# Two-layer gated transformer: token mixing, then attention with sinks

A Trainium2 kernel in Tile, and a series of changes to it. Each change is traced through the code, then its result is given.

A token-mixing layer comes first, and an attention layer over 64 heads in groups of eight follows; its weights stream from DRAM through three `raw` slots and are split into high and low F32R halves by Scalar and Vector. In attention, `units()` lists the projection work ("q", the gate "z", the output "o"), `w_cast` and `w_low` prepare weights ahead, and `emit_unit` issues the matmuls of one unit. A 64-step loop interleaves these units with scores, softmax and, every eight steps, `stage_o` and `emit_y`. It runs under `tc.manual_schedule(engines=engines)`, so PE, Vector and Scalar issue in the order in which the code emits their instructions; the Trainium skill's PSUM page states that the Scalar and Vector queues are strict FIFO and that matmuls start and complete in program order. All accumulators share eight `ps` slots, and Tile supplies the semaphores and slot waits.

## The inputs

The reference program's inputs, by name, type and shape:

~~~text
x: float32 [1, 256, 2048]
c: float32 [1, 2048]
ctx: float32 [1, 256, 2048]
c_ctx: float32 [2048]
norm_g: float32 [2, 2048]
ada_w: float32 [2, 2048, 6144]
ada_b: float32 [2, 6144]
w_out: float32 [2, 4096, 2048]
fnet_w_in: float32 [1, 2048, 8192]
fnet_w_mix: float32 [1, 16, 256, 256]
attn_w_in: float32 [1, 2048, 9216]
attn_sink: float32 [1, 64]
gmlp_w_in: float32 [0, 2048, 12288]
gmlp_w_s: float32 [0, 16, 128, 128]
gmlp_b_s: float32 [0, 16, 128]
gmlp_ln_g: float32 [0, 4096]
gmlp_ln_b: float32 [0, 4096]
final_g: float32 [2048]
~~~

## The kernel

This version passes the check below. Parts that the changes do not touch are left out, as marked.

~~~python
from contextlib import ExitStack, nullcontext
import numpy as np
import concourse.bass as bass
import concourse.tile as tile
from concourse import mybir
from concourse._compat import with_exitstack
from concourse.masks import make_identity
F32 = mybir.dt.float32
F32R = mybir.dt.float32r
AF = mybir.ActivationFunctionType
ALU = mybir.AluOpType
AX = mybir.AxisListType
P = 128
D = 2048
KT = D // P
DB = 4096
NB = DB // P
N = 256
G = 16
GD = 256
NE = 6
EPS = 1e-6
@with_exitstack
def tile_dit(ctx: ExitStack, tc: tile.TileContext, a: dict, out: bass.AP):
    nc = tc.nc
    V, S, PE, GP = nc.vector, nc.scalar, nc.tensor, nc.gpsimd
    const = ctx.enter_context(tc.tile_pool(name="const", bufs=1))
    rawp = ctx.enter_context(tc.tile_pool(name="raw", bufs=3))
    wsp = ctx.enter_context(tc.tile_pool(name="ws", bufs=6))
    actp = ctx.enter_context(tc.tile_pool(name="act", bufs=20))
    pp = ctx.enter_context(tc.tile_pool(name="ps", bufs=8, space=bass.MemoryType.PSUM))
    dram = ctx.enter_context(tc.tile_pool(name="dram", bufs=1, space=bass.MemoryType.DRAM))
    def psum():
        return pp.tile([P, 512], F32, tag="ps", name="ps")
    def raw(src, q=None):
        t = rawp.tile([P, D], F32, tag="raw", name="raw")
        n = src.shape[-1]
        last_dma[0] = (q or nc.sync).dma_start(t[:, :n], src).ins
        return t
    last_dma = [None]
    def act(dt=F32):
        return actp.tile([P, 512], dt, tag="act", name="act")
    def cload(name, shape, q=None, pool=const):
        t = pool.tile(shape, F32, tag=name, name=name)
        (q or nc.gpsimd).dma_start(t, a[name])
        return t
    def split(h, l, src):
        S.copy(h, src)
        V.tensor_tensor(l, src, h.bitcast(F32), op=ALU.subtract)
    def ws(name, dt=F32):
        return wsp.tile([P, 1024], dt, tag="ws", name=name)
    def half_split(t, i):
        h, l = ws("wh", F32R), ws("wl", F32R)
        cast[0] = S.copy(h, t[:, i * 1024 : (i + 1) * 1024]).ins
        V.tensor_tensor(l, t[:, i * 1024 : (i + 1) * 1024], h.bitcast(F32), op=ALU.subtract)
        return h, l
    cast = [None]
    def ws_split(t):
        return [half_split(t, i) for i in range(2)]
    def mm3(o, wh, wl, xh, xl, start, stop):
        PE.matmul(o, wh, xh, start=start, stop=False)
        PE.matmul(o, wh, xl, start=False, stop=False)
        return PE.matmul(o, wl, xh, start=False, stop=stop).ins
    epsd = const.tile([P, 1], F32, name="epsd")
# ... lines 65 to 74 left out
    ident = const.tile([P, P], F32, name="ident")
    make_identity(nc, ident)
    ones = const.tile([P, 1], F32, name="ones")
    GP.memset(ones, 1.0)
    mhalf = const.tile([P, 4], F32, name="mhalf")
    GP.memset(mhalf, -0.5)
    def bcast_rows(r4, dst):
        o = psum()
        for t in range(4):
            PE.matmul(o[:, t * P : (t + 1) * P], r4[:, t : t + 1].broadcast_to([P, P]), ident, start=True, stop=True)
        S.copy(dst, o)
    gs0 = const.tile([P, KT, 2], F32, name="gs0")
    sh0 = const.tile([P, KT, 2], F32, name="sh0")
    gt0 = const.tile([P, KT, 2], F32, name="gt0")
    gs1 = const.tile([P, KT, 2], F32, name="gs1")
    sh1 = const.tile([P, KT, 2], F32, name="sh1")
    gt1 = const.tile([P, KT, 1], F32, name="gt1")
# ... lines 92 to 95 left out
    root_set = const.tile([P, 1], F32, name="root_set")
    S.activation(root_set, epsd, AF.Sqrt)
    sel = const.tile([P, 2], F32, name="sel")
    V.tensor_reduce(sel, ident.rearrange("p (c s) -> p s c", s=32)[:, 0:2, :], axis=AX.X, op=ALU.add)
    def load_uh(g, kh, ld=raw):
        v = ld(a["wu"][g, kh])[:, : 8 * 2 * 127].rearrange("p (k s c) -> p k s c", k=8, s=2)
        m = wsp.tile([P, 8, 127], F32, tag="ws", name="wm")
        V.tensor_tensor(m, v[:, :, 0, :], v[:, :, 1, :], op=ALU.subtract)
        V.tensor_tensor(v[:, :, 0, :], v[:, :, 0, :], v[:, :, 1, :], op=ALU.add)
        return v[:, :, 0, :], m
    def wf(name, dt=F32):
        return wfp.tile([P, 1024], dt, tag="wf", name=name)
    def split_uh(v, m, nms=("m", "p")):
        fl = {}
        for nm, t in [(nm, {"m": m, "p": v}[nm]) for nm in nms]:
            l, h = (wf(f"w{nm}{x}", F32R)[:, : 8 * 127].rearrange("p (k c) -> p k c", k=8) for x in "lh")
            split(h, l, t)
            fl[nm] = (h, l)
        return fl
    def raw_u(src):
        ucnt[0] += 1
        if ucnt[0] % 4:
            return raw(src)
        t = rawu.tile([P, D], F32, tag="rawu", name="rawu")
        nc.sync.dma_start(t[:, : src.shape[-1]], src)
        return t
    ucnt = [0]
    def load_u(g):
        return [split_uh(*f) for f in [load_uh(g, kh, raw_u) for kh in range(2)]]
    lay0 = ctx.enter_context(ExitStack())
    adap = lay0.enter_context(tc.tile_pool(name="ada", bufs=1))
    hxp = lay0.enter_context(tc.tile_pool(name="hx", bufs=14))
    c32 = adap.tile([P, KT, 32], F32, name="c32")
# ... lines 129 to 131 left out
    def hxt(dt=F32):
        return hxp.tile([P, 512], dt, tag="hx", name="hx")
    def h_tile(k):
        return hxt(F32R) if k in outer else act(F32R)
    r_bc = adap.tile([P, 512], F32, name="r_bc")
# ... lines 137 to 140 left out
    sx = sta.enter_context(tc.tile_pool(name="sx", reuse_waits="tile", bufs=1))
    zd = [dram.tile([P, 512], F32, name=f"zd{b}") for b in range(NE)]
    wu0 = []
    with tc.tile_pool(name="st", reuse_waits="tile", bufs=1, side="right") as st, ExitStack() as sts:
        dm = sx.tile([P, 2, N], F32, name="dm")
        ss = st.tile([P, 4, 4], F32, name="ss")
        rr = st.tile([P, 4], F32, name="rr")
        f0 = st.tile([P, KT, 2], F32, name="f0")
        sh16 = st.tile([P, KT, 2], F32, name="sh16")
# ... lines 150 to 152 left out
        def raw_st(src):
            n = ring[0] % ring[1]
            ring[0] += 1
            if n < 3:
                t = rawp.tile([P, D], F32, tag="raw", name="raw")
            elif n < 5:
                t = st.tile([P, D], F32, tag="raw2", name="raw2", bufs=2)
            else:
                t = r3[0].tile([P, D], F32, tag="raw3", name="raw3")
            load(t[:, : src.shape[-1]], src)
            return t
        def load(dst, src):
            with tc.issue_after(last_dma[0]) if last_dma[0] else nullcontext():
                last_dma[0] = nc.sync.dma_start(dst, src).ins
        extp = []
        def ext(dt=F32):
            return extp[0].tile([P, 512], dt, tag="ext", name="ext")
# ... lines 170 to 174 left out
        def ada_load(n):
            i, which, kg = strips[n]
            adat[n] = raw_st(a["awp"][which, i, kg])
        for t in range(4):
            xn.append(sx.tile([P, D], F32, tag="xn", name="xn", bufs=4))
# ... lines 180 to 186 left out
        def pinned():
            return tc.issue_after(pe_end[0]) if pe_end[0] else nullcontext()
        def square(t, n=2, b=0):
            w = 2048 // n
            for c, f in enumerate((S, V)):
                dump = wsp.tile([P, 1024], F32, tag="ws", name="dump")[:, 0:w]
# ... lines 193 to 198 left out
        def norm(s, between=lambda: None, under=lambda: None):
            q = slice(2 * s, 2 * s + 2)
            s2 = st.tile([P, 2], F32, name=f"s2{s}")
            with tc.issue_after(rend[0]) if s else nullcontext():
                V.tensor_reduce(s2, ss[:, q, 0 : 2 if s else 4], axis=AX.X, op=ALU.add)
            v, r, t = (st.tile([P, 2], F32, name=f"r{n}{s}") for n in "vrt")
            chain = root(r, v, t, s2, None, between)[1]
            dh = sx.tile([P, 2, N], F32R, name=f"dh{s}")
            dl = sx.tile([P, 2, N], F32R, name=f"dl{s}")
# ... lines 208 to 217 left out
        def xsplit(t, c):
            h, l = (sx.tile([P, 512], F32R, tag=f"xs{j}", name=f"xs{j}", bufs=4) for j in range(2))
            split(h, l, xn[t][:, c * 512 : (c + 1) * 512])
            xs[t, c] = (h, l)
# ... lines 222 to 233 left out
        def turn_x(s, kps):
            o = {kp: psum() for kp in kps}
            for tt in range(2):
                for kp in kps:
                    for kk in range(2):
                        pe_end[0] = PE.transpose(o[kp][:, kk * N + tt * P : kk * N + (tt + 1) * P], xn[2 * s + tt][:, (2 * kp + kk) * P : (2 * kp + kk + 1) * P], ident).ins
            return o
        def copy_x(s, kp, o):
            xT[kp][s] = hxt() if kp < 4 else act()
            if kp % 2:
                S.copy(xT[kp][s], o)
            else:
                V.tensor_copy(xT[kp][s], o)
        def x_load(kp):
            t = xT[kp][1] = hxt()
            load(t.rearrange("p (k n) -> p k n", k=2), a["xT"][:, 2 * kp : 2 * kp + 2, N : 2 * N])
# ... lines 250 to 264 left out
        def rows_of(which):
            r = st.tile([P, 512], F32, tag="rows", name="rows")
            S.copy(r, oa.pop(which))
            return r
        def turn():
# ... lines 270 to 276 left out
            mod = st.tile([P, 4, 2], F32, tag="mod", name="mod")
# ... lines 278 to 284 left out
        def z_load(i):
            if i:
                t = [wf("wr"), wf("wr"), (ws if i == 2 else wf)("wr")]
            else:
                t = [sx.tile([P, D], F32, tag="xn", name="xn", bufs=4) for _ in range(2)]
# ... lines 290 to 294 left out
        def z_split(i, t):
            h, l = ((wf if i % 2 else ws)(n, F32R) for n in ("wh", "wl"))
            split(h, l, t)
            return h, l
# ... lines 299 to 320 left out
        def z_step(k, bs=range(NE)):
            if not zo:
                zo.extend(psum() for _ in range(NE))
            with pinned():
                for b in bs:
                    pe_end[0] = mm3(zo[b], *zw[k][b], *zx[k], k == 0, k == KT - 1)
            if NE - 1 in bs:
                zx.pop(k)
        def hx_prep(k):
# ... lines 330 to 336 left out
            h, l = (x.rearrange("p (s j) -> p s j", s=2) for x in (h, l))
            with tc.issue_after(z_l[min(k + 1, k // 4 * 4 + 3)]):
                for s in range(2):
                    V.scalar_tensor_tensor(f0[:, k, s : s + 1], rawx[i][s][:, kk * N : kk * N + 1], gs0[:, k, s : s + 1], sh16[:, k, s : s + 1], op0=ALU.mult, op1=ALU.add)
                V.tensor_copy(h[:, :, 0], f0[:, k, :])
                V.tensor_tensor(l[:, :, 0], f0[:, k, :], h[:, :, 0].bitcast(F32), op=ALU.subtract)
            hx.append((h, l))
        early, late = range(NE // 2), range(NE // 2, NE)
        square(0, 4, 0)
        square(0, 4, 2)
# ... lines 347 to 408 left out
        wfp = us.enter_context(tc.tile_pool(name="wfp", reuse_waits="tile", bufs=8))
        extp.append(sts.enter_context(tc.tile_pool(name="extp", reuse_waits="tile", bufs=10, side="right")))
        r3.append(sts.enter_context(tc.tile_pool(name="raw3", reuse_waits="tile", bufs=1, side="right")))
        ub = us.enter_context(tc.tile_pool(name="ub", reuse_waits="tile", bufs=1))
        ch = ub.tile([P, 4, P], F32R, name="ch")
        cl = ub.tile([P, 4, P], F32R, name="cl")
        ring[:] = 0, 6
        for i in range(4):
            for j in range(4):
                k = 4 * i + j
                if j == 0:
                    for m in range(4):
                        if k + m:
                            z_x(k + m)
                if i == 3 and j == 2:
                    with tc.issue_after(z_l[k + 1]):
                        wur = [load_uh(0, kh, raw_st) for kh in range(2)]
                hx_prep(k)
                z_step(k, early)
                if rows and j % 2:
                    turn()
                z_step(k, late)
                if k < 11:
                    ada(10 + 2 * k, 11 + 2 * k)
                if j == 1 and i < 3:
                    wr = z_load(i + 1)
                    for m in range(2):
                        x_load(2 * i + 2 + m)
                if i == 2 and j == 2:
                    cst = wsp.tile([P, 4, P], F32, tag="ws", name="cst")
# ... lines 439 to 450 left out
    uc = us.enter_context(tc.tile_pool(name="uc", reuse_waits="tile", bufs=2, side="right"))
    mk = cload("mk", [96, G], pool=adap)
    wsr = wsp.tile([P, 512], F32, tag="ws", name="wsr")
# ... lines 454 to 459 left out
    ua = us.enter_context(tc.tile_pool(name="ua", reuse_waits="tile", bufs=2))
    def load_m(g):
        m = uc.tile([P, 2, GD], F32, tag="m", name="m", bufs=1) if g else wsp.tile([P, 2, GD], F32, tag="ws", name="m")
        (nc.scalar if g else nc.gpsimd).dma_start(m, a["wm"][g])
        mt = wsp.tile([P, 2, GD], F32, tag="ws", name="mt")
        lr = uc.tile([P, 2, GD], F32R, tag="ml", name="ml")
        mh = uc.tile([P, 2, GD], F32R, tag="mh", name="mh")
# ... lines 467 to 477 left out
        pqh = ua.tile([P, 512], F32R, tag="pqh", name="pqh")
        pql = ua.tile([P, 512], F32R, tag="pql", name="pql")
        split(pqh, pql, o)
        sp = ua.tile([96, GD], F32R, tag="sp", name="sp")
# ... lines 482 to 485 left out
    fd = [dram.tile([P, 512], F32, name=f"fd{b}") for b in range(NB)]
    rawu = us.enter_context(tc.tile_pool(name="rawu", reuse_waits="tile", bufs=1))
    up = us.enter_context(tc.tile_pool(name="up", reuse_waits="tile", bufs=2))
    asp = up.tile([96, 2, 130], F32R, name="asp", bufs=1)
    for g in range(G):
        w = load_u(g) if g else wu0
        if g == 0:
            am = []
            for i in range(2):
                mh = up.tile([P, 2, P], F32R, name=f"mh{i}", bufs=1)
                ml = up.tile([P, 2, P], F32R, name=f"ml{i}", bufs=1)
# ... lines 497 to 517 left out
        if g == 0:
            o2 = psum()[0:64, 0:260].rearrange("p (s j) -> p s j", s=2)
            for k in range(KT):
                for x_ in hx[k]:
                    sp_end = PE.matmul(o2, sphl[k // 8][:, k % 8], x_[:, :, 0:130], start=k == 0 and x_ is hx[k][0], stop=k == KT - 1 and x_ is hx[k][1]).ins
            osl = up.tile([32, 2, 130], F32, name="osl", bufs=1)
            S.copy(osl, o2[32:64])
            osp = up.tile([32, 2, 130], F32, name="osp", bufs=1)
# ... lines 526 to 537 left out
        ph = up.tile([127, 2, 130], F32R, tag="aph", name="aph")
        pl = up.tile([127, 2, 130], F32R, tag="apl", name="apl")
        split(ph, pl, oa["p"])
        def mix(g=g, mh=mh, ml=ml, ph=ph, pl=pl, pqh=pqh, pql=pql, sp=sp):
            for db in range(2):
# ... lines 543 to 551 left out
                gsb = up.tile([P, 2, P], F32, tag="gsb", name="gsb")
                S.copy(gsb, gv)
                ft = up.tile([P, 2, N], F32, tag="ft", name="ft")
# ... lines 555 to 561 left out
    def ada_done(i):
        layer, which, dst = ((0, 2, gt0), (1, 1, gs1), (1, 0, sh1), (1, 2, gt1))[i]
        ns = dst.shape[-1]
        V.tensor_tensor(dst, acc[:, i, 0, :, 0:ns], acc[:, i, 1, :, 0:ns], op=ALU.add)
        V.tensor_tensor(dst, dst, adab[:, layer, which, :, 0:ns], op=ALU.add)
        if (layer, which) == (1, 1):
            V.scalar_tensor_tensor(dst, dst, 1.0, ng[:, 1], op0=ALU.add, op1=ALU.mult)
    def ada_jobs():
        for pieces in ((0,), (1, 2, 3)):
            for kh in range(2):
                cb = adat.tile([P, 2, 1024], F32, tag="cb", name="cb")
# ... lines 573 to 576 left out
                for i in pieces:
                    for fg in range(8):
                        w = raw(a["adw"][i, kh, fg])
                        for f in range(2):
                            wf = w[:, f * 1024 : (f + 1) * 1024]
                            for s in range(2 if i < 3 else 1):
                                V.tensor_tensor_reduce(junk if s == 0 and i < 3 else wf, wf, cb[:, s], 1.0, 0.0, ALU.mult, ALU.add, acc[:, i, kh, fg * 2 + f, s : s + 1])
                        if kh == 1 and fg == 7:
                            ada_done(i)
                        yield
        while True:
            yield
    ada = ada_jobs()
    adat = lay0.enter_context(tc.tile_pool(name="adat", bufs=1))
    junk = adat.tile([P, 1024], F32, name="junk")
    acc = adat.tile([P, 4, 2, KT, 2], F32, name="acc")
    with tc.tile_pool(name="yp", reuse_waits="tile", bufs=32) as ypool:
        ys = []
        for b in range(NB):
            y = ypool.tile([P, 512], F32, tag="y", name="y")
# ... lines 597 to 610 left out
        with tc.tile_pool(name="zp", reuse_waits="tile", bufs=2) as zp:
            def z_out(b, o):
                y = ys[b]
                z = zp.tile([P, 512], F32, tag="z", name="z")
# ... lines 615 to 621 left out
            for kg in range(4):
                wr = rawp.tile([P, D], F32, tag="raw", name="raw")
# ... lines 624 to 641 left out
            for b in range(NE):
                z = zp.tile([P, 512], F32, tag="z", name="z")
                with tc.issue_after(last_dma[0]):
                    nc.sync.dma_start(z, zd[b])
                V.tensor_tensor(ys[b], ys[b], z, op=ALU.mult)
            for b in range(NE + 4, NB):
                w = ws_split(raw(a["wz"][b - 4]))
                with tc.issue_after(last_dma[0]):
# ... lines 650 to 658 left out
        def y_split0(i):
            for j in range(2):
                h, l = hxt(F32R), hxt(F32R)
                split(h, l, ys[i % 16 * 2 + j])
                yy[i, j] = (h, l)
        def evac0(k, o):
            t = xin.pop(0)
            for s in range(2):
                q = slice(s * N, (s + 1) * N)
# ... lines 668 to 672 left out
            if k in (13, 14):
                late.append(t2)
            elif 0 < k < 15:
                V.tensor_tensor(sqs[0], sqs[0], t2, op=ALU.add)
            else:
# ... lines 678 to 686 left out
        for i in range(32):
# ... lines 688 to 700 left out
            if i == 31:
                kv_raw = raw(a["wkv"][0])
                kv_h = wsp.tile([P, 1024], F32R, tag="ws", name="wh")
                kv_l = wsp.tile([P, 1024], F32R, tag="ws", name="wl")
# ... lines 705 to 708 left out
            for j, b in [(j, b) for b in range(8) for j in range(2)] if edge else [(j, b) for j in range(2) for b in range(8)]:
                q = slice(b * P, (b + 1) * P)
                mm3(o[b], w[j][0][:, q], w[j][1][:, q], *yy[i, j], kg + j == 0, kg * 2 + j == NB - 1)
                if kg == 15 and j == 1:
                    evac0(sw * 8 + b, o[b])
    x1d = dram.tile([2, P, D], F32, name="x1d")
    gated = dram.tile([1, D], F32, name="gated")
    vd = dram.tile([8, 32, 16, 64], F32, name="vd")
    def x1_turn(tb, c):
        o = psum()
        for j in range(4):
            p_end[0] = PE.transpose(o[:, j * P : (j + 1) * P], x1[c * 4 + j][:, tb * P : (tb + 1) * P], ident).ins
        turned.append((tb, c, o))
    def x1_out(tb, c, o):
        t = act()
        S.copy(t, o)
        nc.scalar.dma_start(x1d[tb, :, c * 512 : (c + 1) * 512], t)
# ... lines 726 to 728 left out
    gr = const.tile([KT, P], F32, name="gr")
# ... lines 730 to 736 left out
    with tc.issue_after(sq_end[0]):
        for _ in range(2):
            x1_out(*turned.pop(0))
    o = psum()
    for i in (1, 0):
        for t in range(4):
            with tc.issue_after(p_end[0]):
                p_end[0] = PE.matmul(o[:, t * 64 : (t + 1) * 64], sqs[i][:, t * P : (t + 1) * P], ones[:, 0:1].broadcast_to([P, 64]), start=i == 1 and t == 0, stop=i == 0 and t == 3).ins
    qr, qv, qt = (const.tile([P, 4], F32, name=f"q{n}") for n in "rvt")
    with tc.issue_after(add_end[0]):
# ... lines 747 to 749 left out
    with tc.issue_after(rooted):
        for _ in range(2):
            x1_out(*turned.pop(0))
    with tc.issue_after(p_end[0]):
        for tb in range(2):
# ... lines 755 to 768 left out
    l1c = ctx.enter_context(tc.tile_pool(name="l1c", reuse_waits="tile", bufs=1))
# ... lines 770 to 772 left out
    nsink = l1c.tile([P, 64], F32, name="nsink")
    V.tensor_scalar(nsink, sink, -1.0, None, op0=ALU.mult)
    def roped(dst, src, tb, pool, tag="rt", eng=V):
        t2 = pool.tile([P, 512], F32, tag=tag, name="rt")
# ... lines 777 to 784 left out
    with tc.tile_pool(name="h1", reuse_waits="tile", bufs=16) as h1p:
        hx1 = []
        kT = []
        with tc.tile_pool(name="kvp", reuse_waits="tile", bufs=2) as kvp:
            hc1 = []
            for k in range(KT):
                hx = h1p.tile([P, 512], F32R, tag="h1", name="h1")
                hc = kvp.tile([P, 512], F32R, tag="h1c", name="h1c", bufs=16)
                t = kvp.tile([P, 512], F32, tag="ht", name="ht")
# ... lines 794 to 798 left out
                if k == 0:
                    hx_first = (hx_end, hx_act)
                    with tc.issue_after(hx_act):
                        while turned:
                            x1_out(*turned.pop(0))
                hx1.append(hx)
                hc1.append(hc)
# ... lines 806 to 821 left out
            for tb in range(4):
                t = kvp.tile([P, 512], F32, tag="v", name="v", bufs=4)
# ... lines 824 to 826 left out
                t = kvp.tile([P, 512], F32, tag="kr", name="kr", bufs=4)
# ... lines 828 to 839 left out
        y1 = []
        raw1, fin = [None], []
        oA, curw, kg1, yh = [], [None], [0], []
        with tc.tile_pool(name="ye", reuse_waits="tile", bufs=6) as yep, ExitStack() as ats:
            at = ats.enter_context(tc.tile_pool(name="at", reuse_waits="tile", bufs=2))
            kk_hold = []
            kk, qq, obs, szs = {}, {}, {}, {}
            defer = []
            def w1_next():
                n = kg1[0]
                kg1[0] += 1
                if n % 2 == 0:
                    raw1[0] = raw(a["wo1a"][n // 2])
                return half_split(raw1[0], n % 2)
            def y_split(k):
                if k < 6:
                    t = yep.tile([P, 512], F32R, tag='ye', name='ye')
                elif k < 12 or 26 <= k < 28:
                    t = act(F32R)
                else:
                    t = (h1p if k < 26 else fin[0]).tile([P, 512], F32R, tag="h1" if k < 26 else "ys", name="ys", bufs=16 if k < 26 else 6)
                split(t[:, 0:N], t[:, N : 2 * N], y1[k // 2][:, (k % 2) * N : (k % 2 + 1) * N])
                yh.append(t)
            def o1_step(k, os_, wh, wl):
                while len(yh) <= min(k + 2, NB - 1) and (len(yh) < 28 or fin):
                    y_split(len(yh))
                for tb in range(2):
                    mm3(os_[tb], yh[k][:, tb * P : (tb + 1) * P], yh[k][:, N + tb * P : N + (tb + 1) * P], wh, wl, k == 0, k == NB - 1)
            now, posts, rests, turns = [-1], [], [], {}
            def prep_kk(hk):
                kkh = at.tile([P, 512], F32R, tag="kkh", name="kkh")
                kkl = at.tile([P, 512], F32R, tag="kkl", name="kkl")
# ... lines 872 to 879 left out
            def finish_q(hk, oq):
                qr = []
                for tb in range(2):
# ... lines 883 to 889 left out
                    qr.append(t)
                if now[0] < 0:
                    prep_kk(hk)
                    for p2 in range(2):
                        defer.append(lambda p2=p2: q_cast(hk, p2, q_turn(p2, qr)))
                else:
                    posts.append((now[0] + 1, lambda: prep_kk(hk)))
                    for p2 in range(2):
                        turns[now[0] + 2 + p2] = lambda p2=p2: (hk, p2, q_turn(p2, qr))
            def q_turn(p2, qr):
                o = psum()
                for pr in range(2):
                    for tb in range(2):
                        c = (p2 * 2 + pr) * P
                        PE.transpose(o[:, (pr * 2 + tb) * P : (pr * 2 + tb + 1) * P], qr[tb][:, c : c + P], ident)
                return o
            def q_cast(hk, p2, o):
                qa = at.tile([P, 512], F32R, tag="qa", name="qa")
                qb = at.tile([P, 512], F32R, tag="qb", name="qb")
                S.copy(qa[0:64, :], o[0:64, :])
                S.copy(qb[64:128, :], o[64:128, :])
                def low():
                    V.tensor_tensor(qa[64:128, :], o[0:64, :], qa[0:64, :].bitcast(F32), op=ALU.subtract)
                    V.tensor_tensor(qb[0:64, :], o[64:128, :], qb[64:128, :].bitcast(F32), op=ALU.subtract)
                qq[hk, p2] = (qa, qb)
                second(low)
            def units():
                order = [("q", 0)]
                for hk in range(8):
                    if hk < 7:
                        order.append(("q", hk + 1))
                    else:
                        order += [("o", n) for n in range(5)]
                    order += [("z", b) for b in range(hk * 4, hk * 4 + 4)]
                for kind, n in order:
                    if kind == "q":
                        oq = []
                        for kg in range(4):
                            for i in range(2):
                                yield kind, n, kg * 2 + i, oq
                    elif kind == "o":
                        yield kind, n, 0, None
                    else:
                        oz = []
                        for i in range(2):
                            yield kind, n, i, oz
                for k in range(10, 28, 2):
                    yield "o", k // 2, 0, None
            ulist = list(units())
            raws1 = {}
            pos = [0]
            def prep(u):
                kind, n, i, _ = u
                if kind == "o":
                    if i == 1:
                        return None
                    return w1_next()
                src = (kind, n, i // 2)
                if src not in raws1:
                    raws1[src] = raw(a["wq"][n, i // 2] if kind == "q" else a["wz1"][n])
                return half_split(raws1[src], i % 2)
            ready = {}
            def w_cast(n):
                if n >= len(ulist) or n in ready:
                    return
                kind, b, i, _ = ulist[n]
                if kind == "o":
                    if b % 2 == 0:
                        raw1[0] = raw(a["wo1a"][b // 2])
                    t, i = raw1[0], b % 2
                    kg1[0] = b + 1
                else:
                    src = (kind, b, i // 2)
                    if src not in raws1:
                        raws1[src] = raw(a["wq"][b, i // 2] if kind == "q" else a["wz1"][b])
                    t, i = raws1[src], i % 2
                h = ws("wh", F32R)
                cast[0] = S.copy(h, t[:, i * 1024 : (i + 1) * 1024]).ins
                ready[n] = [h, None, t[:, i * 1024 : (i + 1) * 1024]]
            def w_low(n):
                if n < len(ulist) and ready[n][1] is None:
                    ready[n][1] = ws("wl", F32R)
                    V.tensor_tensor(ready[n][1], ready[n][2], ready[n][0].bitcast(F32), op=ALU.subtract)
            def w_prep(n):
                w_cast(n)
                w_low(n)
            def second(f):
                if now[0] < 0:
                    f()
                else:
                    rests.append((now[0], f))
            def post(f):
                if now[0] < 0:
                    f()
                else:
                    posts.append((now[0] + 1, f))
            def emit_unit():
                if pos[0] >= len(ulist):
                    return
                kind, n, i, o = ulist[pos[0]]
                w = ready.pop(pos[0])[:2]
                if pos[0] == 3:
                    kk_hold.append(cast[0])
                pos[0] += 1
                if kind == "o":
                    if n == 0 and i == 0:
                        oA.extend([psum(), psum()])
                    for i in range(2):
                        o1_step(n * 2 + i, oA, *(t[:, i * 512 : (i + 1) * 512] for t in w))
                    return
                wh, wl = w
                if kind == "q":
                    if i == 0:
                        o += [psum(), psum()]
                    for j in range(2):
                        k = i * 2 + j
                        q = slice(j * 512, (j + 1) * 512)
                        for tb in range(2):
                            mm3(o[tb], hx1[k][:, tb * P : (tb + 1) * P], hx1[k][:, N + tb * P : N + (tb + 1) * P], wh[:, q], wl[:, q], k == 0, k == KT - 1)
                    if i == 7:
                        post(lambda: finish_q(n, o))
                else:
                    if i == 0:
                        o.append(psum())
                    for k in range(i * 8, i * 8 + 8):
                        q = slice((k % 8) * P, (k % 8 + 1) * P)
                        for part in (0, 1) if k < KT - 1 else (1, 0):
                            if part == 0:
                                PE.matmul(o[0], wh[:, q], hx1[k], start=k == 0, stop=k == KT - 1)
                            else:
                                PE.matmul(o[0][:, 0:N], wl[:, q], hx1[k][:, 0:N], start=False, stop=False)
                    if i == 1:
                        post(lambda: finish_z(n, o[0]))
            def finish_z(n, o):
                if n % 4 == 0:
                    szs[n // 4] = at.tile([P, 4, N], F32, tag="th", name="th", bufs=1)
                th = szs[n // 4][:, n % 4, :]
                zs = at.tile([P, N], F32, tag="zs", name="zs", bufs=3)
                S.copy(zs, o[:, N : 2 * N])
                def total():
                    V.tensor_tensor(zs, o[:, 0:N], zs, op=ALU.add)
                    S.activation(th, zs, AF.Tanh, scale=0.5)
                    rests.append((now[0] + 1, lambda: V.scalar_tensor_tensor(th, th, 1.0, zs, op0=ALU.add, op1=ALU.mult)))
                second(total)
            pts, hds = {}, {}
            def s_mm(i):
                hk, blk, hh = i // 8, i // 2, i % 2
                p2, pr = (blk % 4) // 2, blk % 2
                kkh, kkl = kk[hk]
                q2 = qq[hk, p2][hh]
                so = []
                for tb in range(2):
                    o = psum()
                    st = q2[:, (pr * 2 + tb) * P : (pr * 2 + tb + 1) * P]
                    PE.matmul(o, st, kkh, start=True, stop=False)
                    PE.matmul(o, st, kkl, start=False, stop=True)
                    so.append(o)
                hds[i] = so
            def s_max(i):
                so = hds[i]
                mx = at.tile([P, 2], F32, tag="mx", name="mx")
                for tb in range(2):
                    V.tensor_tensor_reduce(so[tb], so[tb], mask[:, tb, :], -0.125, nsink[:, i : i + 1], ALU.add, ALU.min, mx[:, tb : tb + 1])
                hds[i] = mx, so
            def s_exp(i):
                mx, so = hds[i]
                pt = at.tile([P, 2, 512], F32, tag="p", name="p")
                sm = at.tile([P, 2], F32, tag="sm", name="sm")
                es = at.tile([P, 2], F32, tag="es", name="es")
# ... lines 1059 to 1062 left out
            def s_norm(i):
                pt, sm, es = hds.pop(i)
                V.tensor_tensor(sm, sm, es, op=ALU.add)
                V.reciprocal(sm, sm)
                for tb in range(2):
                    S.activation(pt[:, tb, :], pt[:, tb, :], AF.Copy, scale=sm[:, tb : tb + 1])
                pts[i] = pt
            pall = at.tile([P, 2, 16, 4, 2, 32], F32, tag="pall", name="pall", bufs=1)
            vrep = [None]
            def load_v(hk):
                vrep[0] = at.tile([P, 16, 64], F32, tag="vr", name="vr", bufs=1)
                for b in range(4):
                    nc.gpsimd.dma_start(vrep[0][b * 32 : b * 32 + 32], vd[hk])
            def x_turn(i):
                V.transpose(pall[:, i % 2, :, i // 2 % 4].rearrange("p b t i -> p t b i"), pts.pop(i).rearrange("p t (b j) -> p t b j", j=32))
            def stage_o():
                oo = [psum() for _ in range(4)]
                for b in range(16):
                    for hh in range(2):
                        for g in range(4):
                            q = slice(g * 32, g * 32 + 32)
                            PE.matmul(oo[g][hh * 64 : hh * 64 + 64, 0:N], vrep[0][q, b, :], pall[q, hh, b].rearrange("p k t i -> p (k t i)"), start=b == 0, stop=b == 15)
                return oo
            def emit_y(hk, oo):
                th = szs.pop(hk)
                for p2 in range(2):
                    y1.append(act())
                    for g in range(4):
                        dst, z = (x.rearrange("p k (t g i) -> p k t g i", t=2, g=4)[:, :, :, g, :] for x in (y1[-1].rearrange("p (k n) -> p k n", k=2), th[:, p2 * 2 : p2 * 2 + 2]))
                        src = oo[g][:, p2 * P : (p2 + 1) * P].rearrange("p (k t i) -> p k t i", k=2, t=2)
                        V.scalar_tensor_tensor(dst, src, 0.5, z, op0=ALU.mult, op1=ALU.mult)
            for i in range(10):
                w_prep(pos[0])
                w_prep(pos[0] + 1)
                emit_unit()
            load_v(0)
            w_prep(pos[0])
            w_prep(pos[0] + 1)
            engines = {mybir.EngineType.PE, mybir.EngineType.DVE, mybir.EngineType.Activation}
            def run(jobs):
                for p in [p for p in jobs if p[0] <= now[0]]:
                    jobs.remove(p)
                    p[1]()
            early = (16, 24, 32, 40, 48, 56)
            share = (1, 2, 3, 2, 2, 2, 2, 2)
            with tc.manual_schedule(engines=engines):
                for f in defer:
                    f()
                w_cast(pos[0] + 2)
                emit_unit()
                w_low(pos[0] + 1)
                s_mm(0)
                w_cast(pos[0] + 2)
                for i in range(64):
                    now[0], m = i, share[i % 8] + (i > 61)
                    oo = None
                    s_max(i)
                    if i:
                        x_turn(i - 1)
                    emit_unit()
                    s_exp(i)
                    run(posts)
                    w_cast(pos[0] + 2)
                    s_norm(i)
                    w_low(pos[0] + 1)
                    if i + 1 < 64:
                        s_mm(i + 1)
                    run(rests)
                    if i % 8 == 0 and i:
                        oo = stage_o()
                        w_low(pos[0] + 2)
                        emit_y(i // 8 - 1, oo)
                        load_v(i // 8)
                    if i in early:
                        y_split(len(yh))
                        y_split(len(yh))
                    for _ in range(m - 1):
                        w_low(pos[0] + 2)
                        emit_unit()
                        w_cast(pos[0] + 2)
                    if i in turns:
                        args = turns.pop(i)()
                        posts.append((i + 1, lambda args=args: q_cast(*args)))
                x_turn(63)
                oo = stage_o()
                emit_unit()
                emit_y(7, oo)
            ats.close()
            with tc.tile_pool(name="fin", reuse_waits="tile", bufs=1) as fp:
                fin.append(fp)
                gbc = fp.tile([P, D], F32, name="gbc")
                nc.gpsimd.dma_start(gbc, gated.broadcast_to([P, D]))
# ... lines 1155 to 1159 left out
                fg = fp.tile([P, D], F32, name="fg")
                nc.gpsimd.dma_start(fg, a["fg"].broadcast_to([P, D]))
                ss = fp.tile([P, 10], F32, name="ss")
                def evac(tb, cb, o):
                    q, t, x = slice(cb * 512, (cb + 1) * 512), act(), x2[tb][cb]
                    V.tensor_tensor(t, o, gbc[:, q], op=ALU.mult)
                    V.tensor_tensor(x, x, t, op=ALU.add)
                    S.activation(t, x, AF.Square, accum_out=ss[:, tb * 4 + cb : tb * 4 + cb + 1])
                    if cb < 3:
                        GP.tensor_tensor(x, x, fg[:, q], op=ALU.mult)
                def part(tb, j, o):
                    q, t, x = slice(1536 + j * 256, 1792 + j * 256), act()[:, 0:256], x2[tb][3][:, j * 256 : (j + 1) * 256]
                    V.tensor_tensor(t, o, gbc[:, q], op=ALU.mult)
                    V.tensor_tensor(x, x, t, op=ALU.add)
                    S.activation(t, x, AF.Square, accum_out=ss[:, 8 + j : 9 + j])
                def known(tb, w, src, b):
                    t = fp.tile([P, 1], F32, tag=f"kn{w}{tb}", name="kn")
# ... lines 1177 to 1179 left out
                    u = fp.tile([P, 1], F32, tag=f"ku{w}{tb}", name="ku")
                    V.tensor_scalar(u, src, 1.0 / D, b, op0=ALU.mult, op1=ALU.add)
                    return u
                for k in range(28, NB, 2):
                    w = w1_next()
                    for i in range(2):
                        o1_step(k + i, oA, *(t[:, i * 512 : (i + 1) * 512] for t in w))
# ... lines 1187 to 1189 left out
                for kg in range(16):
                    w = ws_split(raw(a["wo1b"][kg]))
                    for j in range(2):
                        k = kg * 2 + j
                        wh, wl = w[j]
                        for tb in range(2):
                            for c in range(2):
                                q = slice(c * 512, (c + 1) * 512)
                                mm3(o[tb][c], yh[k][:, tb * P : (tb + 1) * P], yh[k][:, N + tb * P : N + (tb + 1) * P], wh[:, q], wl[:, q], k == 0, k == NB - 1)
                for tb in range(2):
                    for c in range(2):
                        evac(tb, 1 + c, o[tb][c])
                o = [psum() for _ in range(2)]
                def step(k, tb, wh, wl, q=slice(0, 512)):
                    mm3(o[tb][:, q], yh[k][:, tb * P : (tb + 1) * P], yh[k][:, N + tb * P : N + (tb + 1) * P], wh[:, q], wl[:, q], k == 0, k == (NB - 1, NB - 5)[tb])
                def finish(tb, col, base):
                    r, v, t = (fp.tile([P, 1], F32, name=f"f{n}{tb}") for n in "rvt")
                    root(r, v, t, ss[:, col : col + 1], base)
                    for c in (2, 0, 3, 1):
                        t = x2[tb][c]
                        if c == 3:
                            V.scalar_tensor_tensor(t, t, r, fg[:, c * 512 : (c + 1) * 512], op0=ALU.mult, op1=ALU.mult)
                        elif c == 2:
                            V.tensor_scalar(t, t, r, None, op0=ALU.mult)
                        else:
                            S.activation(t, t, AF.Copy, scale=r)
                        (nc.scalar if tb and c == 1 else nc.sync).dma_start(out[tb * P : (tb + 1) * P, c * 512 : (c + 1) * 512], t)
                held = []
                for kg in range(8):
# ... lines 1219 to 1247 left out
                for j in range(2):
                    oh = psum()[:, 0:256]
                    for i, (k, (wh, wl)) in enumerate(held[-4:]):
                        q = slice(j * 256, (j + 1) * 256)
                        mm3(oh, yh[k][:, P : 2 * P], yh[k][:, N + P : 2 * N], wh[:, q], wl[:, q], i == 0, i == 3)
                    part(1, j, oh)
                    if j == 0:
                        last = known(1, 1, ss[:, 8:9], base[1][:, 0:1])
                finish(1, 9, last)
def _perm():
    j = np.arange(N)
    return np.where(j <= 128, j, 384 - j)
def _tables():
# ... lines 1261 to 1277 left out
    inv = np.float32(10000.0) ** (-np.arange(16, dtype=np.float32) / np.float32(16))
    pos = np.stack([np.floor(tok / 64), tok % 64], 1)
    an = (pos[:, :, None] * inv[None, None, :]).astype(f64)
    cs = np.stack([np.cos(an), np.cos(an)], 2).reshape(N, 64)
    sn = np.stack([-np.sin(an), np.sin(an)], 2).reshape(N, 64)
# ... lines 1283 to 1290 left out
def _layout(i):
# ... lines 1292 to 1316 left out
    m["wz0"] = ac(wf[:, DB : DB + 512].reshape(4, 4, P, 512).transpose(0, 2, 1, 3).reshape(4, P, D))
    m["wz"] = ac(wf[:, DB + 512 :].reshape(KT, P, NB - 4, P).transpose(2, 1, 0, 3).reshape(NB - 4, P, D))
    wo = i["w_out"][0]
    m["wo0"] = ac(wo.reshape(16, 2, P, 2, 1024).transpose(3, 0, 2, 1, 4).reshape(2, 16, P, D))
# ... lines 1321 to 1325 left out
    m["wq"] = ac(wa[:, :DB].reshape(4, 4, P, 8, 512).transpose(3, 0, 2, 1, 4).reshape(8, 4, P, D))
    m["wz1"] = ac(wa[:, DB + 1024 :].reshape(KT, P, NB, P).transpose(2, 1, 0, 3).reshape(NB, P, D))
    w1 = i["w_out"][1]
    for nm, c0, kn, cn in (("wo1a", 0, 4, 512), ("wo1b", 512, 2, 1024), ("wo1c", 1536, 4, 512)):
        m[nm] = ac(w1[:, c0 : c0 + cn].reshape(NB // kn, kn, P, cn).transpose(0, 2, 1, 3).reshape(NB // kn, P, D))
    m["sink"] = ac(np.broadcast_to(i["attn_sink"][0], (P, 64)))
    m["fg"] = ac(i["final_g"].reshape(1, D))
    return m
_OUT = (N, D)
def kernel(**inputs):
# ... lines 1336 to 1340 left out
    aps = {k: nc.dram_tensor(f"in_{k}", v.shape, F32, kind="ExternalInput").ap() for k, v in arrays.items()}
    out = nc.dram_tensor("out_0", _OUT, F32, kind="ExternalOutput").ap()
# ... lines 1343 to 1347 left out
~~~

## The check

Each version is built for the chip and then run in the instruction-level simulator with its race detector on. The run must end, and the outputs must be finite and agree with the reference within bounds. A version can fail by a data race (a PSUM bank conflict among them), a semaphore race, a deadlock, NaN or inf, wrong values, a read of memory that it has not written, or a refusal by the build. The simulator fills memory that was never written with NaN and refuses most reads of bytes that still belong to an earlier tile. Tile gives a tile its slot at its first write; tiles of one tag take their slots in the order in which the code first writes them, while other ready work may be reordered; a deadlock over slots is found when the kernel is built.

## Change 1, to the kernel above

~~~diff
--- before.py
+++ after.py
@@ -1130,12 +1130,8 @@
                     run(rests)
                     if i % 8 == 0 and i:
                         oo = stage_o()
-                        w_low(pos[0] + 2)
                         emit_y(i // 8 - 1, oo)
                         load_v(i // 8)
-                    if i in early:
-                        y_split(len(yh))
-                        y_split(len(yh))
                     for _ in range(m - 1):
                         w_low(pos[0] + 2)
                         emit_unit()
~~~

The change drops the `y_split` calls at the `early` steps and the `w_low(pos[0] + 2)` after `stage_o`, so the splits come only from `o1_step`. Two things are to be checked: whether every unit that `emit_unit` pops from `ready` already has its `wl` half, and whether the twenty `act` slots hold all live `y1` and split tiles at each `y_split` and `emit_y`.

A loop step that starts at position p has units p to p+2 cast, and p and p+1 with `wl`. `emit_unit()` pops p, `w_cast(pos[0] + 2)` casts p+3, and `w_low(pos[0] + 1)` completes p+2. Each extra emission runs its own `w_low(pos[0] + 2)` before it pops its unit. The removed call ran only at `i % 8 == 0`, where `share[0]` is 1 and no extra emission follows. The step still ends with the same lead, so every popped unit has both halves.

Of the lines printed, only `emit_y` and `y_split` take `act` tiles inside the loop. Units 120 to 124 are "o" 0 to 4 and go out at steps 54 to 57; the bound `k + 2` makes them split 0 to 11, six into `ye` and six into `act`. By then `emit_y` has made 14 `y1` tiles, and 14 + 6 = 20 even with nothing released.

`y_split(26)` comes in unit 140, after splits 0 to 25 have read `y1[0]` to `y1[12]`; those 13 slots serve splits 26 and 27 and `emit_y(7)`. Split 12, the first into `h1p`, is in unit 133, after the last "z" unit, 132. Every slot is found.

Verdict: it passes the check.

Result: the version passed the check.

## Change 2, on top of change 1

~~~diff
--- before.py
+++ after.py
@@ -854,7 +854,7 @@
             def y_split(k):
                 if k < 6:
                     t = yep.tile([P, 512], F32R, tag='ye', name='ye')
-                elif k < 12 or 26 <= k < 28:
+                elif k < 10 or 26 <= k < 28:
                     t = act(F32R)
                 else:
                     t = (h1p if k < 26 else fin[0]).tile([P, 512], F32R, tag="h1" if k < 26 else "ys", name="ys", bufs=16 if k < 26 else 6)
@@ -919,7 +919,7 @@
                     if hk < 7:
                         order.append(("q", hk + 1))
                     else:
-                        order += [("o", n) for n in range(5)]
+                        order += [("o", n) for n in range(4)]
                     order += [("z", b) for b in range(hk * 4, hk * 4 + 4)]
                 for kind, n in order:
                     if kind == "q":
@@ -933,7 +933,7 @@
                         oz = []
                         for i in range(2):
                             yield kind, n, i, oz
-                for k in range(10, 28, 2):
+                for k in range(8, 28, 2):
                     yield "o", k // 2, 0, None
             ulist = list(units())
             raws1 = {}
@@ -1095,6 +1095,8 @@
                 w_prep(pos[0])
                 w_prep(pos[0] + 1)
                 emit_unit()
+                if i >= 8 and defer:
+                    defer.pop(0)()
             load_v(0)
             w_prep(pos[0])
             w_prep(pos[0] + 1)
@@ -1103,11 +1105,9 @@
                 for p in [p for p in jobs if p[0] <= now[0]]:
                     jobs.remove(p)
                     p[1]()
-            early = (16, 24, 32, 40, 48, 56)
+            early = (11, 12, 13, 14, 19, 20, 54, 55, 56, 57)
             share = (1, 2, 3, 2, 2, 2, 2, 2)
             with tc.manual_schedule(engines=engines):
-                for f in defer:
-                    f()
                 w_cast(pos[0] + 2)
                 emit_unit()
                 w_low(pos[0] + 1)
@@ -1128,6 +1128,8 @@
                     if i + 1 < 64:
                         s_mm(i + 1)
                     run(rests)
+                    if i in early:
+                        y_split(len(yh))
                     if i % 8 == 0 and i:
                         oo = stage_o()
                         emit_y(i // 8 - 1, oo)
~~~

The change moves `y_split(10)` and `y_split(11)` to `h1p`, places four "o" units before the last "z" units, runs `defer` earlier, and splits once per new `early` step. Two things are to be checked: whether `units()` yields each "o" index once, in a count that the emissions exhaust, and whether every `y_split` into `h1p` follows the last "z" read of the `hx1` tile it replaces.

`units()` lists 64 "q" units, 64 "z" units, and "o" 0–3 and then 4–13, which is 142. Emissions are 10 before the block, 1 before the loop, 8 × 16 + 2 in it and 1 after it, also 142. Each "o" index is emitted once.

Units 120–123 are "o" 0–3, and 124–131 are "z" 28–31. `early` makes splits 0–5 by step 20, 6 at step 54 and 7 at step 55; unit 123 at step 56 makes 8 and 9. The entry 56 then calls `y_split(10)`, which goes to `h1p`. All 16 slots of tag `h1` hold the 16 `hx1` tiles.

Even units 124–130 read `hx1[0]` to `hx1[7]`, odd ones the rest, so no slot frees before unit 130. Scalar has cast weights only through unit 126, and `w_cast(130)` stands at step 58, behind the split's `S.copy`. The copy waits for a slot, the slot for unit 130, unit 130 for its cast, and the cast for the copy. The tile of split 10 never gets a slot.

Verdict: it deadlocks.

Result: the version deadlocked.

~~~text
DeadlockException: Deadlock detected!
Tile ys_14955 (needed by I-14956, InstTensorCopy from kernel.py::48) is waiting for a slot of tag 'h1' of pool 'h1' (bufs=16); all of that tag's slots are held by h1_9306, h1_9327, h1_9336, h1_9345, h1_9354, h1_9363, h1_9372, h1_9381, h1_9390, h1_9399, h1_9408, h1_9417, h1_9426, h1_9435, h1_9444, h1_9453.
Tile raw_15288 (needed by I-15289, InstDMACopy from kernel.py::38) is waiting for a slot of tag 'raw' (without tag= or offset=, a tile's tag is its name) of pool 'raw' (bufs=3); all of that tag's slots are held by raw_14938, raw_15167, raw_15235.
[cut]
~~~

## Change 3, to the kernel above

~~~diff
--- before.py
+++ after.py
@@ -854,14 +854,14 @@
             def y_split(k):
                 if k < 6:
                     t = yep.tile([P, 512], F32R, tag='ye', name='ye')
-                elif k < 12 or 26 <= k < 28:
+                elif k < 10 or 26 <= k < 28:
                     t = act(F32R)
                 else:
                     t = (h1p if k < 26 else fin[0]).tile([P, 512], F32R, tag="h1" if k < 26 else "ys", name="ys", bufs=16 if k < 26 else 6)
                 split(t[:, 0:N], t[:, N : 2 * N], y1[k // 2][:, (k % 2) * N : (k % 2 + 1) * N])
                 yh.append(t)
             def o1_step(k, os_, wh, wl):
-                while len(yh) <= min(k + 2, NB - 1) and (len(yh) < 28 or fin):
+                while len(yh) <= min(k + 3, NB - 1) and (len(yh) < 28 or fin):
                     y_split(len(yh))
                 for tb in range(2):
                     mm3(os_[tb], yh[k][:, tb * P : (tb + 1) * P], yh[k][:, N + tb * P : N + (tb + 1) * P], wh, wl, k == 0, k == NB - 1)
@@ -919,7 +919,7 @@
                     if hk < 7:
                         order.append(("q", hk + 1))
                     else:
-                        order += [("o", n) for n in range(5)]
+                        order += [("o", 0), ("o", 1)]
                     order += [("z", b) for b in range(hk * 4, hk * 4 + 4)]
                 for kind, n in order:
                     if kind == "q":
@@ -933,7 +933,7 @@
                         oz = []
                         for i in range(2):
                             yield kind, n, i, oz
-                for k in range(10, 28, 2):
+                for k in range(4, 28, 2):
                     yield "o", k // 2, 0, None
             ulist = list(units())
             raws1 = {}
@@ -1095,6 +1095,8 @@
                 w_prep(pos[0])
                 w_prep(pos[0] + 1)
                 emit_unit()
+                if i >= 8 and defer:
+                    defer.pop(0)()
             load_v(0)
             w_prep(pos[0])
             w_prep(pos[0] + 1)
@@ -1103,11 +1105,9 @@
                 for p in [p for p in jobs if p[0] <= now[0]]:
                     jobs.remove(p)
                     p[1]()
-            early = (16, 24, 32, 40, 48, 56)
+            early = (11, 12, 13, 14, 19, 20, 54, 55, 56, 57)
             share = (1, 2, 3, 2, 2, 2, 2, 2)
             with tc.manual_schedule(engines=engines):
-                for f in defer:
-                    f()
                 w_cast(pos[0] + 2)
                 emit_unit()
                 w_low(pos[0] + 1)
@@ -1128,14 +1128,12 @@
                     if i + 1 < 64:
                         s_mm(i + 1)
                     run(rests)
+                    if i in early:
+                        y_split(len(yh))
                     if i % 8 == 0 and i:
                         oo = stage_o()
-                        w_low(pos[0] + 2)
                         emit_y(i // 8 - 1, oo)
                         load_v(i // 8)
-                    if i in early:
-                        y_split(len(yh))
-                        y_split(len(yh))
                     for _ in range(m - 1):
                         w_low(pos[0] + 2)
                         emit_unit()
~~~

The change leaves two "o" units before the last "z" units, lengthens the `o1_step` lookahead, moves two splits to `h1p`, and re-times `defer` and `early`. Two things are to be checked: whether `y_split(10)` comes after the last "z" matmul on `hx1`, and whether the eight `ps` slots cover `oA`, the open "z" tile, the scores and `stage_o` together at `i == 56`.

Units 120 and 121 are "o" 0 and 1, 122–129 are "z" 28–31, and 130 onward are "o" 2–13. `early` makes splits 0–5 by step 20 and 6–9 at steps 54–57. The lookahead first asks for split 10 at `k` = 7, which is unit 131 at step 60. The last "z" read of `hx1` is unit 129 at step 59, so this order holds.

At step 56 `oA` holds two `ps` slots and keeps them to the end. Unit 122 opened the tile of "z" 28 at step 55 and unit 123 closes it at step 56, but `finish_z` is posted for step 57: one slot. `s_mm(57)` runs before `stage_o`: two slots. `stage_o` asks for four, and 2 + 1 + 2 + 4 = 9 against 8.

The matmul into `oo[3]` waits for a slot. The scores are held for `s_max(57)`, which Vector reaches only after `emit_y(6)`. The "z" tile is held for `finish_z`, whose Scalar copy follows `s_exp(57)`, which needs `s_max(57)`. `emit_y(6)` needs `oo[3]`, so the circle closes.

Verdict: it deadlocks.

Result: the version deadlocked.

~~~text
DeadlockException: Deadlock detected!
Tile vr_15103 (needed by I-15104, InstDMACopy from kernel.py::1075) is waiting for a slot of tag 'vr' (without tag= or offset=, a tile's tag is its name) of pool 'at' (bufs=1); all of that tag's slots are held by vr_14403.
Tile ps_14964 (needed by I-14968, InstMatmult from kernel.py::1084) is waiting for a slot of tag 'ps' (without tag= or offset=, a tile's tag is its name) of pool 'ps' (bufs=8); all of that tag's slots are held by ps_14821, ps_14822, ps_14896, ps_14951, ps_14954, ps_14961, ps_14962, ps_14963.
Tile raw_15296 (needed by I-15297, InstDMACopy from kernel.py::38) is waiting for a slot of tag 'raw' (without tag= or offset=, a tile's tag is its name) of pool 'raw' (bufs=3); all of that tag's slots are held by raw_14941, raw_15175, raw_15243.
[cut]
~~~

## Change 4, to the kernel above

~~~diff
--- before.py
+++ after.py
@@ -854,14 +854,14 @@
             def y_split(k):
                 if k < 6:
                     t = yep.tile([P, 512], F32R, tag='ye', name='ye')
-                elif k < 12 or 26 <= k < 28:
+                elif k < 10 or 26 <= k < 28:
                     t = act(F32R)
                 else:
                     t = (h1p if k < 26 else fin[0]).tile([P, 512], F32R, tag="h1" if k < 26 else "ys", name="ys", bufs=16 if k < 26 else 6)
                 split(t[:, 0:N], t[:, N : 2 * N], y1[k // 2][:, (k % 2) * N : (k % 2 + 1) * N])
                 yh.append(t)
             def o1_step(k, os_, wh, wl):
-                while len(yh) <= min(k + 2, NB - 1) and (len(yh) < 28 or fin):
+                while len(yh) <= min(k + 3, NB - 1) and (len(yh) < 28 or fin):
                     y_split(len(yh))
                 for tb in range(2):
                     mm3(os_[tb], yh[k][:, tb * P : (tb + 1) * P], yh[k][:, N + tb * P : N + (tb + 1) * P], wh, wl, k == 0, k == NB - 1)
@@ -919,7 +919,7 @@
                     if hk < 7:
                         order.append(("q", hk + 1))
                     else:
-                        order += [("o", n) for n in range(5)]
+                        order += [("o", n) for n in range(4)]
                     order += [("z", b) for b in range(hk * 4, hk * 4 + 4)]
                 for kind, n in order:
                     if kind == "q":
@@ -933,7 +933,7 @@
                         oz = []
                         for i in range(2):
                             yield kind, n, i, oz
-                for k in range(10, 28, 2):
+                for k in range(8, 28, 2):
                     yield "o", k // 2, 0, None
             ulist = list(units())
             raws1 = {}
@@ -1095,6 +1095,8 @@
                 w_prep(pos[0])
                 w_prep(pos[0] + 1)
                 emit_unit()
+                if i >= 8 and defer:
+                    defer.pop(0)()
             load_v(0)
             w_prep(pos[0])
             w_prep(pos[0] + 1)
@@ -1103,11 +1105,9 @@
                 for p in [p for p in jobs if p[0] <= now[0]]:
                     jobs.remove(p)
                     p[1]()
-            early = (16, 24, 32, 40, 48, 56)
+            early = (11, 12, 13, 14, 19, 20, 52, 53, 54, 55)
             share = (1, 2, 3, 2, 2, 2, 2, 2)
             with tc.manual_schedule(engines=engines):
-                for f in defer:
-                    f()
                 w_cast(pos[0] + 2)
                 emit_unit()
                 w_low(pos[0] + 1)
@@ -1128,14 +1128,12 @@
                     if i + 1 < 64:
                         s_mm(i + 1)
                     run(rests)
+                    if i in early:
+                        y_split(len(yh))
                     if i % 8 == 0 and i:
                         oo = stage_o()
-                        w_low(pos[0] + 2)
                         emit_y(i // 8 - 1, oo)
                         load_v(i // 8)
-                    if i in early:
-                        y_split(len(yh))
-                        y_split(len(yh))
                     for _ in range(m - 1):
                         w_low(pos[0] + 2)
                         emit_unit()
~~~

The change places four "o" units before the last "z" units, lengthens the `o1_step` lookahead to `k + 3`, gives `act` splits only to `k` below 10 and 26–27, and re-times `defer` and `early`. Two things are to be checked: whether the `ps` slots suffice for `stage_o` at `i == 56`, and whether no `y_split` reaches `h1p` before the "z" units finish with `hx1`.

Units 120–123 are "o" 0–3 and 124–131 are "z" 28–31, so no "z" tile is open at step 56. `oA` holds two `ps` slots, `s_mm(57)` takes two and `stage_o` four, which is exactly 8. That count requires the two score tiles of step 56 to be gone, and `s_exp(56)`, which takes `mx, so = hds[i]`, comes after `emit_unit()` in that step.

`early` has made splits 0–9 by step 55. Unit 123, emitted at the top of step 56, calls `o1_step` with `k` = 7, where `len(yh) <= min(k + 3, NB - 1)` reads 10 <= 10. `y_split(10)` therefore goes to `h1p`, whose 16 slots hold the 16 `hx1` tiles.

Units 124–131 still read those tiles, and none is free before unit 130. `w_cast(130)` is on Scalar behind the split's `S.copy`: copy, slot, unit 130, cast and copy form a circle. `s_exp(56)` is behind the same copy, so the old scores stay. PE then counts 2 + 2 + 2, and `stage_o` gets two of its four slots. The build deadlocks.

Verdict: it deadlocks.

Result: the version deadlocked.

~~~text
DeadlockException: Deadlock detected!
Tile vr_15100 (needed by I-15101, InstDMACopy from kernel.py::1075) is waiting for a slot of tag 'vr' (without tag= or offset=, a tile's tag is its name) of pool 'at' (bufs=1); all of that tag's slots are held by vr_14403.
Tile raw_15232 (needed by I-15233, InstDMACopy from kernel.py::38) is waiting for a slot of tag 'raw' (without tag= or offset=, a tile's tag is its name) of pool 'raw' (bufs=3); all of that tag's slots are held by raw_14876, raw_14941, raw_15164.
Tile ys_14926 (needed by I-14927, InstTensorCopy from kernel.py::48) is waiting for a slot of tag 'h1' of pool 'h1' (bufs=16); all of that tag's slots are held by h1_9306, h1_9327, h1_9336, h1_9345, h1_9354, h1_9363, h1_9372, h1_9381, h1_9390, h1_9399, h1_9408, h1_9417, h1_9426, h1_9435, h1_9444, h1_9453.
[cut]
~~~

## Change 5, on top of change 1

~~~diff
--- before.py
+++ after.py
@@ -854,7 +854,7 @@
             def y_split(k):
                 if k < 6:
                     t = yep.tile([P, 512], F32R, tag='ye', name='ye')
-                elif k < 12 or 26 <= k < 28:
+                elif k < 10 or 26 <= k < 28:
                     t = act(F32R)
                 else:
                     t = (h1p if k < 26 else fin[0]).tile([P, 512], F32R, tag="h1" if k < 26 else "ys", name="ys", bufs=16 if k < 26 else 6)
@@ -919,7 +919,7 @@
                     if hk < 7:
                         order.append(("q", hk + 1))
                     else:
-                        order += [("o", n) for n in range(5)]
+                        order += [("o", n) for n in range(4)]
                     order += [("z", b) for b in range(hk * 4, hk * 4 + 4)]
                 for kind, n in order:
                     if kind == "q":
@@ -933,7 +933,7 @@
                         oz = []
                         for i in range(2):
                             yield kind, n, i, oz
-                for k in range(10, 28, 2):
+                for k in range(4, 28, 2):
                     yield "o", k // 2, 0, None
             ulist = list(units())
             raws1 = {}
@@ -1095,6 +1095,8 @@
                 w_prep(pos[0])
                 w_prep(pos[0] + 1)
                 emit_unit()
+                if i >= 8 and defer:
+                    defer.pop(0)()
             load_v(0)
             w_prep(pos[0])
             w_prep(pos[0] + 1)
@@ -1103,11 +1105,9 @@
                 for p in [p for p in jobs if p[0] <= now[0]]:
                     jobs.remove(p)
                     p[1]()
-            early = (16, 24, 32, 40, 48, 56)
+            early = (11, 12, 13, 14, 19, 20, 52, 53, 54, 55)
             share = (1, 2, 3, 2, 2, 2, 2, 2)
             with tc.manual_schedule(engines=engines):
-                for f in defer:
-                    f()
                 w_cast(pos[0] + 2)
                 emit_unit()
                 w_low(pos[0] + 1)
@@ -1128,6 +1128,8 @@
                     if i + 1 < 64:
                         s_mm(i + 1)
                     run(rests)
+                    if i in early:
+                        y_split(len(yh))
                     if i % 8 == 0 and i:
                         oo = stage_o()
                         emit_y(i // 8 - 1, oo)
~~~

The change yields "o" units 0–3 before the last "z" units, starts the closing "o" loop at `k = 4`, moves two splits to `h1p`, and re-times `defer` and `early`. Two things are to be checked: whether the emitted units accumulate each `k` below 28 into `oA` exactly once, and whether `y_split` first writes `h1p` only after the last "z" read of `hx1`.

`order` gains "o" 0–3 as units 120–123, and the "z" units become 124–131. The closing loop `for k in range(4, 28, 2)` then yields "o" 2 to 13 as units 132–143. The list has 144 units, with "o" 2 and 3 in it twice. Emissions are 10, 1, 8 × 16 + 2 and 1, together 142.

`oA` starts at `k == 0` only, so the second pass over "o" 2 and 3 adds the products of `k` = 4 to 7 again. Units 142 and 143, "o" 12 and 13, are cast but never popped, so `k` = 24 to 27 are never added. `w_cast(143)` has set `kg1` to 14, and the loop after `ats.close()` resumes at `k` = 28, so nothing restores them.

Splits 0–9 are made by step 55 and go to `ye` and `act`. Split 10, the first into `h1p`, needs `k` = 8, which is unit 134, after the last "z" read in unit 131. That place holds, and the program ends, but the sum for columns 0–511 has four blocks doubled and four missing.

Verdict: it gives wrong values.

Result: the version gave wrong values.

~~~text
output 0 (1, 256, 2048): relative error 1.973e-01 (under 2e-2 is asked for); farthest at (0, 50, 97): 1.9363791942596436 for 12.953644752502441
~~~

## Change 6, on top of change 1

~~~diff
--- before.py
+++ after.py
@@ -854,14 +854,14 @@
             def y_split(k):
                 if k < 6:
                     t = yep.tile([P, 512], F32R, tag='ye', name='ye')
-                elif k < 12 or 26 <= k < 28:
+                elif k < 10:
                     t = act(F32R)
                 else:
                     t = (h1p if k < 26 else fin[0]).tile([P, 512], F32R, tag="h1" if k < 26 else "ys", name="ys", bufs=16 if k < 26 else 6)
                 split(t[:, 0:N], t[:, N : 2 * N], y1[k // 2][:, (k % 2) * N : (k % 2 + 1) * N])
                 yh.append(t)
             def o1_step(k, os_, wh, wl):
-                while len(yh) <= min(k + 2, NB - 1) and (len(yh) < 28 or fin):
+                while len(yh) <= min(k + 3, NB - 1) and (len(yh) < 26 or fin):
                     y_split(len(yh))
                 for tb in range(2):
                     mm3(os_[tb], yh[k][:, tb * P : (tb + 1) * P], yh[k][:, N + tb * P : N + (tb + 1) * P], wh, wl, k == 0, k == NB - 1)
@@ -918,8 +918,6 @@
                 for hk in range(8):
                     if hk < 7:
                         order.append(("q", hk + 1))
-                    else:
-                        order += [("o", n) for n in range(5)]
                     order += [("z", b) for b in range(hk * 4, hk * 4 + 4)]
                 for kind, n in order:
                     if kind == "q":
@@ -927,13 +925,11 @@
                         for kg in range(4):
                             for i in range(2):
                                 yield kind, n, kg * 2 + i, oq
-                    elif kind == "o":
-                        yield kind, n, 0, None
                     else:
                         oz = []
                         for i in range(2):
                             yield kind, n, i, oz
-                for k in range(10, 28, 2):
+                for k in range(0, 26, 2):
                     yield "o", k // 2, 0, None
             ulist = list(units())
             raws1 = {}
@@ -1091,10 +1087,12 @@
                         dst, z = (x.rearrange("p k (t g i) -> p k t g i", t=2, g=4)[:, :, :, g, :] for x in (y1[-1].rearrange("p (k n) -> p k n", k=2), th[:, p2 * 2 : p2 * 2 + 2]))
                         src = oo[g][:, p2 * P : (p2 + 1) * P].rearrange("p (k t i) -> p k t i", k=2, t=2)
                         V.scalar_tensor_tensor(dst, src, 0.5, z, op0=ALU.mult, op1=ALU.mult)
-            for i in range(10):
+            for i in range(11):
                 w_prep(pos[0])
                 w_prep(pos[0] + 1)
                 emit_unit()
+                if i >= 8 and defer:
+                    defer.pop(0)()
             load_v(0)
             w_prep(pos[0])
             w_prep(pos[0] + 1)
@@ -1103,14 +1101,8 @@
                 for p in [p for p in jobs if p[0] <= now[0]]:
                     jobs.remove(p)
                     p[1]()
-            early = (16, 24, 32, 40, 48, 56)
             share = (1, 2, 3, 2, 2, 2, 2, 2)
             with tc.manual_schedule(engines=engines):
-                for f in defer:
-                    f()
-                w_cast(pos[0] + 2)
-                emit_unit()
-                w_low(pos[0] + 1)
                 s_mm(0)
                 w_cast(pos[0] + 2)
                 for i in range(64):
@@ -1140,9 +1132,10 @@
                         args = turns.pop(i)()
                         posts.append((i + 1, lambda args=args: q_cast(*args)))
                 x_turn(63)
-                oo = stage_o()
-                emit_unit()
-                emit_y(7, oo)
+                now[0] = 64
+                run(rests)
+                run(posts)
+                emit_y(7, stage_o())
             ats.close()
             with tc.tile_pool(name="fin", reuse_waits="tile", bufs=1) as fp:
                 fin.append(fp)
@@ -1176,7 +1169,7 @@
                     u = fp.tile([P, 1], F32, tag=f"ku{w}{tb}", name="ku")
                     V.tensor_scalar(u, src, 1.0 / D, b, op0=ALU.mult, op1=ALU.add)
                     return u
-                for k in range(28, NB, 2):
+                for k in range(26, NB, 2):
                     w = w1_next()
                     for i in range(2):
                         o1_step(k + i, oA, *(t[:, i * 512 : (i + 1) * 512] for t in w))
~~~

The change puts all "o" units after the "z" units, moves the `k = 26` pair behind `ats.close()`, emits eleven units up front, and removes the `early` list. Two things are to be checked: whether `kg1` and `raw1` still give `w1_next` the weights of `k = 26`, and whether the single `th` slot can pass from `szs[6]` to `szs[7]` around `emit_y(6)` without a cyclic wait.

The list has 64 + 64 + 13 = 141 units, and 11 + 130 emissions use it up. `w_cast` for "o" 12 loads `a["wo1a"][6]` into `raw1[0]` and sets `kg1` to 13. The first `w1_next` sees 13, loads nothing and splits half 1. A `wo1a` tile packs four `k` of 512 columns, so that half is `k` = 26 and 27. Splitting stops at 26 until `fin` is set, and splits 26–31 fit the six `ys` slots.

"z" 28 is units 120 and 121, the latter at step 55. `finish_z(28)` runs in the posts of step 56 and `total` in `run(rests)`, ahead of `stage_o`. Its Tanh into `th` waits until `emit_y(6)` has read `szs[6]`.

Before `emit_y(6)` Vector has the `zs` sum and the product of "z" 27, and neither needs that Tanh. `stage_o` reads `pall`, complete with `x_turn(55)`. Its four `ps` tiles, two scores, and "z" 28 and 29 make 8. `emit_y(6)` thus needs nothing queued behind the Tanh, and the wait runs one way. Split 10 is in unit 131, after the last "z" unit, 127.

Verdict: it passes the check.

Result: the version passed the check.

## Change 7, on top of change 1

~~~diff
--- before.py
+++ after.py
@@ -854,14 +854,14 @@
             def y_split(k):
                 if k < 6:
                     t = yep.tile([P, 512], F32R, tag='ye', name='ye')
-                elif k < 12 or 26 <= k < 28:
+                elif k < 10 or 26 <= k < 28:
                     t = act(F32R)
                 else:
                     t = (h1p if k < 26 else fin[0]).tile([P, 512], F32R, tag="h1" if k < 26 else "ys", name="ys", bufs=16 if k < 26 else 6)
                 split(t[:, 0:N], t[:, N : 2 * N], y1[k // 2][:, (k % 2) * N : (k % 2 + 1) * N])
                 yh.append(t)
             def o1_step(k, os_, wh, wl):
-                while len(yh) <= min(k + 2, NB - 1) and (len(yh) < 28 or fin):
+                while len(yh) <= min(k + 3, NB - 1) and (len(yh) < 28 or fin):
                     y_split(len(yh))
                 for tb in range(2):
                     mm3(os_[tb], yh[k][:, tb * P : (tb + 1) * P], yh[k][:, N + tb * P : N + (tb + 1) * P], wh, wl, k == 0, k == NB - 1)
@@ -918,8 +918,6 @@
                 for hk in range(8):
                     if hk < 7:
                         order.append(("q", hk + 1))
-                    else:
-                        order += [("o", n) for n in range(5)]
                     order += [("z", b) for b in range(hk * 4, hk * 4 + 4)]
                 for kind, n in order:
                     if kind == "q":
@@ -927,13 +925,11 @@
                         for kg in range(4):
                             for i in range(2):
                                 yield kind, n, kg * 2 + i, oq
-                    elif kind == "o":
-                        yield kind, n, 0, None
                     else:
                         oz = []
                         for i in range(2):
                             yield kind, n, i, oz
-                for k in range(10, 28, 2):
+                for k in range(0, 28, 2):
                     yield "o", k // 2, 0, None
             ulist = list(units())
             raws1 = {}
@@ -1095,6 +1091,8 @@
                 w_prep(pos[0])
                 w_prep(pos[0] + 1)
                 emit_unit()
+                if i >= 8 and defer:
+                    defer.pop(0)()
             load_v(0)
             w_prep(pos[0])
             w_prep(pos[0] + 1)
@@ -1103,11 +1101,9 @@
                 for p in [p for p in jobs if p[0] <= now[0]]:
                     jobs.remove(p)
                     p[1]()
-            early = (16, 24, 32, 40, 48, 56)
+            early = (11, 12, 13, 14, 19, 20, 54, 55, 56, 57)
             share = (1, 2, 3, 2, 2, 2, 2, 2)
             with tc.manual_schedule(engines=engines):
-                for f in defer:
-                    f()
                 w_cast(pos[0] + 2)
                 emit_unit()
                 w_low(pos[0] + 1)
@@ -1128,6 +1124,8 @@
                     if i + 1 < 64:
                         s_mm(i + 1)
                     run(rests)
+                    if i in early:
+                        y_split(len(yh))
                     if i % 8 == 0 and i:
                         oo = stage_o()
                         emit_y(i // 8 - 1, oo)
~~~

The change puts all fourteen "o" units after the "z" units, lengthens the `o1_step` lookahead, moves two splits to `h1p`, runs `defer` earlier, and splits once per new `early` step. Two things are to be checked: whether the `th` slot can pass from `szs[6]` to `szs[7]` given the Scalar and Vector order at `i == 56`, and whether `y_split(10)` follows the last "z" read of `hx1`.

Units 120 and 121 are now "z" 28; unit 121 goes out at step 55, so `finish_z(28)` runs in `run(posts)` at step 56. It makes the `th` tile of `szs[7]` and queues `total` for `run(rests)` of the same step. There `S.activation(th, zs, AF.Tanh, scale=0.5)` is the tile's first write. Tag `th` has one slot, held by `szs[6]`, whose last reader is `emit_y(6)`, later in step 56.

Between the two stands the `early` entry 56, which calls `y_split(8)`. Its `S.copy` is behind the Tanh on Scalar. Its `V.tensor_tensor` reads that copy's high half and is ahead of `emit_y(6)` on Vector. The Tanh waits for the slot, the slot for `emit_y(6)`, `emit_y(6)` for the subtraction, the subtraction for the copy, and the copy for the Tanh.

Split 9 would follow at step 57, and split 10 first comes at `k` = 7 in unit 131, after the last "z" unit, 127. That order on `hx1` holds; the build deadlocks over `th`.

Verdict: it deadlocks.

Result: the version deadlocked.

~~~text
DeadlockException: Deadlock detected!
Tile raw_15301 (needed by I-15302, InstDMACopy from kernel.py::38) is waiting for a slot of tag 'raw' (without tag= or offset=, a tile's tag is its name) of pool 'raw' (bufs=3); all of that tag's slots are held by raw_14951, raw_15187, raw_15255.
Tile th_14948 (needed by I-14969, InstActivation from kernel.py::1027) is waiting for a slot of tag 'th' (without tag= or offset=, a tile's tag is its name) of pool 'at' (bufs=1); all of that tag's slots are held by th_14642.
Tile ps_15157 (needed by I-15158, InstMatmult from kernel.py::1040) is waiting for a slot of tag 'ps' (without tag= or offset=, a tile's tag is its name) of pool 'ps' (bufs=8); all of that tag's slots are held by ps_14903, ps_14961, ps_14964, ps_14973, ps_14974, ps_14975, ps_14976, ps_15124.
[cut]
~~~
